# A change to a kernel

A Trainium2 kernel in Tile. Each change is traced through the code before it is run; then its result is given, and at the end why.

## The inputs

From the reference program:

~~~python
D_MODEL = 1024
BATCH = 1
SEQ = 128
DEPTH = 2
DEC_BATCH = 1
DEC_SEQ = 512
PAST_LEN = 256
GRID_W = 64
D_FF = 2816
N_MOD = 9
NORM_EPS = 1e-6
CHUNK = 128
D_SSM = 256
SSM_HEADS = 4
SSM_HEAD_DIM = 64
SSM_STATE = 128
SSM_GROUPS = 2
SSM_CONV = 3
SSM_CONV_CH = D_SSM + 2 * SSM_GROUPS * SSM_STATE
SSM_IN = D_SSM + SSM_CONV_CH + 2 * SSM_HEADS
D_HY = 256
HY_ORDER = 2
HY_CONV = 3
HY_BANDS = 16
HY_EMB = 1 + 2 * HY_BANDS
HY_HIDDEN = 64
HY_FAST_DECAY = 0.3
HY_SLOW_DECAY = 1.5
HY_TARGET = 1e-2
HY_IN = (HY_ORDER + 1) * D_HY
HY_FILT = 2 * HY_ORDER * D_HY
D_RET = 256
RET_HEADS = 4
RET_HEAD_DIM = 64
RET_IN = 4 * D_RET
ATT_HEADS = 4
ATT_KV_HEADS = 2
HEAD_DIM = 64
D_ATT = ATT_HEADS * HEAD_DIM
ATT_IN = D_ATT + 2 * ATT_KV_HEADS * HEAD_DIM
WINDOW = 128
ATT_BLOCK = 128
ROPE_BASE = 10000.0
D_MIX = D_SSM + D_HY + D_RET + D_ATT
D_IN = SSM_IN + HY_IN + RET_IN + ATT_IN
kernel_name = 'hybrid_ssd_hyena_retention_swa_prefix_trunk'
~~~

The reference program's inputs, by name, type and shape:

~~~text
x_prompt: float32 [1, 128, 1024]
x_sample: float32 [1, 512, 1024]
cache_k: float32 [1, 2, 256, 2, 64]
cache_v: float32 [1, 2, 256, 2, 64]
state_ssd: float32 [1, 2, 2, 4, 128, 64]
state_ret: float32 [1, 2, 2, 4, 64, 64]
c: float32 [1, 1024]
c_ctx: float32 [1024]
w_mod: float32 [2, 1024, 9216]
b_mod: float32 [2, 9216]
norm_w: float32 [2, 3, 1024]
ffn_w_in: float32 [2, 2, 1024, 5632]
ffn_w_out: float32 [2, 2, 2816, 1024]
mix_w_in: float32 [2, 1024, 3336]
mix_w_out: float32 [2, 1024, 1024]
ssd_conv_w: float32 [2, 3, 768]
ssd_conv_b: float32 [2, 768]
ssd_dt_bias: float32 [2, 2, 4]
ssd_a_log: float32 [2, 2, 4]
ssd_d: float32 [2, 4]
ssd_norm_w: float32 [2, 256]
hy_conv_w: float32 [2, 3, 768]
hy_conv_b: float32 [2, 768]
hy_w1: float32 [2, 33, 64]
hy_b1: float32 [2, 64]
hy_w2: float32 [2, 64, 64]
hy_b2: float32 [2, 64]
hy_w3: float32 [2, 64, 1024]
hy_freq: float32 [2, 64]
hy_bias: float32 [2, 2, 256]
ret_decay_logit: float32 [2, 2, 4]
ret_gn_w: float32 [2, 256]
attn_q_norm: float32 [2, 64]
attn_k_norm: float32 [2, 64]
attn_sink: float32 [2, 4]
~~~

## The kernel

This version passes the check below. Parts that the changes do not touch are left out, as marked.

~~~python
import math
from contextlib import ExitStack, contextmanager
import numpy as np
import concourse.bass as bass
import concourse.tile as tile
from concourse import mybir
from concourse.masks import make_identity
F32 = mybir.dt.float32
F32R = mybir.dt.float32r
AF = mybir.ActivationFunctionType
ALU = mybir.AluOpType
AX = mybir.AxisListType
PSUM = bass.MemoryType.PSUM
ADD, SUB, MUL, MAX, MIN, POW = ALU.add, ALU.subtract, ALU.mult, ALU.max, ALU.min, ALU.pow
NL = 2
# ... lines 16 to 22 stand in the diff
class PCols:
    def __init__(self):
        self.n = 0
        for name, w in (
            ("norm_w", 24), ("b_mod", 72), ("ssd_cw", 18), ("ssd_cb", 6), ("hy_cw", 18), ("hy_cb", 6),
            ("ssd_nw", 2), ("gn_w", 2), ("dt_bias", 1), ("hy_b1", 1), ("hy_b2", 1), ("hy_fr", 1),
            ("a_log", 8), ("d_skip", 4), ("sink", 4), ("dlog", 8), ("dlog2", 4),
        ):
            setattr(self, name, slice(self.n, self.n + w))
# ... lines 32 to 36 left out
class Trunk:
    def __init__(self, ctx, tc, I, O, tap=None):
        self.ctx, self.tc, self.nc, self.I, self.O = ctx, tc, tc.nc, I, O
        self.tap = tap or (lambda name, ap: None)
    def tt(self, out, a, b, op):
        self.nc.vector.tensor_tensor(out, a, b, op=op)
# ... lines 43 to 45 left out
        else:
            self.nc.vector.tensor_scalar(out, a, s1, s2, op0=op0, op1=op1)
    def stt(self, out, a, s, b, op0, op1):
        self.nc.vector.scalar_tensor_tensor(out, a, s, b, op0=op0, op1=op1)
    def act(self, out, in_, f, **k):
# ... lines 51 to 56 stand in the diff
        return self.nc.tensor.matmul(out, lhsT=lhsT, rhs=rhs, start=start, stop=stop, **k)
    def tr(self, out, in_):
        n = in_.shape[0]
        b = in_.base_partition()
        self.nc.tensor.transpose(out, in_, self.ident[b : b + n, b : b + n])
    def mx(self, *shape):
        self.turn = (self.turn + 1) % 5
        if self.wide and self.turn >= 3:
# ... lines 65 to 67 left out
        return self.shaped(t, shape)
    @staticmethod
    def shaped(t, shape):
        n = int(np.prod(shape))
        t = t[:, :n]
        if len(shape) == 2:
            t = t.rearrange("p (a b) -> p a b", a=shape[0])
        elif len(shape) == 3:
            t = t.rearrange("p (a b c) -> p a b c", a=shape[0], b=shape[1])
        elif len(shape) == 4:
            t = t.rearrange("p (a b c d) -> p a b c d", a=shape[0], b=shape[1], c=shape[2])
        return t
    def small(self, shape, tag, bufs=2, dt=F32):
        return self.sp.tile(shape, dt, tag=tag, name=tag, bufs=bufs)
    def rsqrt(self, out, in_, scale):
        n = in_.shape[0]
        w = int(np.prod(in_.shape[1:]))
        v = self.small([128, 8], "rsq", bufs=4)
        self.ts(v[:n, :w], in_, scale, MUL, EPS, ADD)
        self.nc.gpsimd.tensor_tensor(out, v[:n, :w], self.mhalf[:n, :w], op=POW)
    def setup(self):
        tc, nc, ctx, I = self.tc, self.nc, self.ctx, self.I
        pool = lambda name, bufs=1, **k: ctx.enter_context(tc.tile_pool(name=name, bufs=bufs, **k))
        self.cp = cp = pool("const")
        self.sp = pool("small", 2)
        self.wp = pool("w", 3)
        self.ringp = pool("ring", NB)
# ... lines 95 to 101 stand in the diff
        self.ones = cp.tile([128, 128], F32, name="ones")
        nc.gpsimd.memset(self.ones, 1.0)
        self.mhalf = cp.tile([128, 8], F32, name="mhalf")
        nc.gpsimd.memset(self.mhalf, -0.5)
        self.sel = cp.tile([128, 2], F32, name="sel")
# ... lines 107 to 113 stand in the diff
        for li in range(NL):
            t = cp.tile([128, PC.n], F32, name=f"par{li}")
# ... lines 116 to 126 stand in the diff
    def ring(self, name, n=640, dt=F32):
        return self.ringp.tile([128, n], dt, tag="ring", name=name)
    def xnew(self):
        t = [self.ring(f"x{m}") for m in range(8)]
# ... lines 131 to 142 left out
    def setup_mix(self, cp):
        I = self.I
        self.tri = cp.tile([128, 2, 128], F32, name="tri")
        self.dma(self.tri, I["tri"])
        self.amask = cp.tile([128, 640], F32, name="amask")
        self.dma(self.amask, I["amask"])
        self.rope = cp.tile([128, 2, 4, 64], F32, name="rope")
        self.dma(self.rope, I["rope"])
        self.lag = cp.tile([128, 2, 128], F32, name="lag")
        self.dma(self.lag, I["lag"])
        self.ramp = cp.tile([128, 4], F32, name="ramp")
        self.dma(self.ramp, I["ramp"])
    @contextmanager
    def tmp(self):
        with self.tc.tile_pool(name="tmp", bufs=2, side="right", reuse_waits="tile") as self.tp:
            yield
    def modulation_start(self, li, idx, pool, blocks=range(4)):
        pm = self.par[li]
        for cb in blocks:
            cb += 4 * idx
            ps = self.mx(256)
            for kh in range(2):
                raw = pool.tile([128, 1024], F32, tag="wms", name="wms", bufs=WMS)
                self.dma(raw, self.I["wmod"][cb, kh])
                for kt in range(4):
                    self.mm(ps[32 * kt : 32 * kt + 32, :], self.cs[:, kh * 4 + kt, :],
                            raw[:, kt * 256 : (kt + 1) * 256], start=kh == 0, stop=kh == 1)
            row = pool.tile([128, 256], F32, tag="modrow", name="modrow", bufs=2)
            self.acopy(row, ps)
# ... lines 172 to 175 left out
            self.tt(self.mod[li][:, 2 * cb : 2 * cb + 2, :], p2, b.unsqueeze(2).to_broadcast([128, 2, 2]), ADD)
            self.mod_finish(li, idx, 2 * cb - 8 * idx, 2)
    def mod_finish(self, li, idx, first, count):
        pm = self.par[li]
        m = self.mod[li][:, 8 * idx + first : 8 * idx + first + count, :]
        n, what = divmod(idx, 3)
        if what == 1:
            nw = pm[:, PC.norm_w][:, 8 * n + first : 8 * n + first + count].unsqueeze(2).to_broadcast([128, count, 2])
            self.stt(self.sc[li][:, n, first : first + count], m, 1.0, nw, ADD, MUL)
        elif what == 2:
            self.ts(self.gate[li][:, n, first : first + count], m, 1.0 if n == 1 else 0.5, MUL)
    def condb_start(self, pool):
        cb = pool.tile([128, 2, 1024], F32, name="condb", bufs=1)
        for j in range(4):
            row = self.ring("condrow")[:1, :512]
# ... lines 191 to 193 left out
            self.act(cb[:, j // 2, 512 * (j % 2) : 512 * (j % 2) + 512], ps, AF.Silu)
        return cb
    def modulation(self, todo, pool, tiles=range(8), bufs=2, pin=False, cb=None):
        nc = self.nc
        if cb is None:
            cb = pool.tile([128, 2, 1024], F32, name="condb", bufs=1)
            self.dma(cb, self.I["condb"])
            self.act(cb, cb, AF.Silu)
        for li, idx in todo:
            for mt in tiles:
                mt += 8 * idx
                raw = pool.tile([128, 1024], F32, tag="wm", name="wm", bufs=bufs)
                self.dma(raw, self.I["wmodT"][li, mt])
                for st in range(2):
                    junk = pool.tile([128, 1024], mybir.dt.bfloat16, tag="wmj", name="wmj", bufs=1)
                    i = self.modpiece(junk, raw, cb[:, st], self.mod[li][:, mt, st : st + 1])
                    if pin:
                        self.tc.keep_in_program_order(i)
                        if st == 0:
                            yield
                self.tt(self.mod[li][:, mt], self.mod[li][:, mt],
                        self.par[li][:, PC.b_mod][:, mt : mt + 1].to_broadcast([128, 2]), ADD)
                if idx % 3 == 1:
                    self.mod_finish(li, idx, mt - 8 * idx, 1)
                elif mt == 8 * idx + 7:
                    self.mod_finish(li, idx, 0, 8)
                yield
    def modpiece(self, junk, raw, cb, out):
        return self.nc.vector.tensor_tensor_reduce(junk, raw, cb, 1.0, 0.0, op0=MUL, op1=ADD, accum_out=out)
    def norm_stats(self, g, adder, pin):
        s = self.tp.tile([128, 320], F32, tag="nsum", name="nsum", bufs=2)
        for m in range(8):
            if m == 0:
                self.act(s, self.x[m][g], AF.Square)
            else:
                sq = self.tp.tile([128, 320], F32, tag="nt", name="nsq", bufs=2)
                self.act(sq, self.x[m][g], AF.Square)
                adder.tensor_tensor(s, s, sq, op=ADD)
        ps = self.mx(8)
        for j in range(5):
            i = self.mm(ps[:64, j : j + 1], s[:, 64 * j : 64 * j + 64], self.ones[:, 0:1])
            if pin:
                self.tc.keep_in_program_order(i)
        rs = self.small([64, 5], "nrs")
        self.rsqrt(rs, ps[:64, 0:5], 1.0 / 1024)
        dg = self.tp.tile([128, 320], F32, tag="nt", name="ndg", bufs=2)[:64].rearrange("p (a b) -> p a b", a=5)
        self.tt(dg, self.ident[:64, :64].unsqueeze(1).to_broadcast([64, 5, 64]),
                rs.unsqueeze(2).to_broadcast([64, 5, 64]), MUL)
# ... lines 242 to 247 stand in the diff
            m = j + 4 * i
            self.tt(t[:, i], self.x[m][g], pb, MUL)
            for a, b, st in GCOLS[g]:
                self.act(t[:, i, a:b], t[:, i, a:b], AF.Identity, scale=self.sc[li][:, n, m, st : st + 1],
                         bias=self.mod[li][:, 24 * n + m, st : st + 1])
        return t
# ... lines 254 to 287 stand in the diff
        self.tt(r[:, 1], r[:, 1], b(1, 1), ADD)
        self.split(self.T[0][:, j, 2], self.T[1][:, j, 2], r[:, 1])
    @contextmanager
    def factors(self):
        with self.tc.tile_pool(name="fac", bufs=1, side="left", reuse_waits="tile") as p:
            self.T = [p.tile([128, 4, 3, 320], F32R, name=f"t{q}") for q in "hl"]
            yield
    def rawload(self, src, n):
        raw = self.wp.tile([128, 1024], F32, tag="raw", name="raw", bufs=RB)[:, :n]
        self.dma(raw, src)
# ... lines 298 to 303 stand in the diff
            self.mm(ps, wh, h, start=k == 0, stop=False)
# ... lines 305 to 327 stand in the diff
            c = slice(512 * half + 128 * j, 512 * half + 128 * j + 128)
            k = {} if first else {"skip_group_check": True}
# ... lines 330 to 347 stand in the diff
        add = lambda o, a, b, op: nc.gpsimd.tensor_tensor(o, a, b, op=op)
        ab = self.wsplit(gate)
        add(sa[:, 0], a21, a11, SUB)
        add(sb[:, 0], a21, a22, ADD)
        add(sa[:, 1], sb[:, 0], a11, SUB)
        add(sb[:, 1], a12, sa[:, 1], SUB)
        new = lambda pool, tag, name: pool.tile([128, 512], F32, tag=tag, name=name)[:, :320]
# ... lines 355 to 361 stand in the diff
        self.product(A, ab, 0, "B11", True, False)
        p1 = copied(A, "p1")
        self.tt(sg[:, :320], B, p1, ADD)
        self.act(sg[:, :320], sg[:, :320], AF.Silu)
        wa = self.wsplit(sa.rearrange("p a b -> p (a b)"))
        self.product(C, wa, 0, "T3", True, False)
        p7 = copied(C, "p7")
        yield
        w4 = self.wsplit(a22)
# ... lines 371 to 374 left out
        self.tt(sg[:, :320], q, sg[:, :320], MUL)
        gh = self.ring("gh", 640, F32R)
        gl = self.ring("gl", 640, F32R)
        if halves:
            self.split(gh[:, :320], gl[:, :320], sg[:, :320])
        yield
        wb = self.wsplit(sb.rearrange("p a b -> p (a b)"))
        self.product(A, wb, 0, "T1", False, False)
        self.tt(p7, A, p7, ADD)
        yield
        self.product(A, wb, 1, "B22", False, True)
        self.act(sg[:, 320:], A, AF.Silu)
        self.tt(sg[:, 320:], p7, sg[:, 320:], MUL)
# ... lines 388 to 397 stand in the diff
            def finish(q):
                for _ in q:
                    pass
            def down(ff, nk):
                G, self.G = self.G[:nk], self.G[nk:]
                for m in range(8):
                    hi, lo = self.wload(I["ffnoutA"][li, w, m, :, ff * 128 : (ff + nk) * 128], nk * 128)
                    for g in range(2):
# ... lines 406 to 417 stand in the diff
                next(q)
                if prev is not None:
# ... lines 420 to 435 stand in the diff
                for m in range(8):
                    if g and m == NPOS:
                        next(done, None)
                    ps = self.mmp.tile([128, 512], F32, tag="mm", name="mm")[:, :320]
                    parts = []
                    for k in range(nk):
                        b, j = divmod(m * nk + k, 8)
                        parts.append((ws[b][0][:, j * 128 : (j + 1) * 128],
                                      ws[b][1][:, j * 128 : (j + 1) * 128]) + G[k][g])
                    self.mm3(ps, parts)
                    self.accumulate(li, n, m, g, ps)
                if g:
                    next(done, None)
# ... lines 449 to 454 stand in the diff
        self.ts(a, ps, b, ADD, fr, MUL)
        magic = 12582912.0
        self.ts(k, a, 1.0 / (2.0 * math.pi), MUL, magic, ADD)
        self.ts(k, k, magic, SUB)
        for c in TWO_PI:
            self.stt(a, k, -c, a, MUL, ADD)
        self.ts(a, a, 3.1415925, MIN, -3.1415925, MAX)
        self.act(a, a, AF.Sin)
    def load_tables(self, pool, names=("fe", "fo", "ie")):
        I = self.I
# ... lines 465 to 472 left out
    def filters(self, layers):
        nc, I = self.nc, self.I
        out = {}
        with self.tc.tile_pool(name="filt", bufs=1, reuse_waits="tile") as p:
# ... lines 477 to 487 left out
            for li in layers:
# ... lines 489 to 493 left out
                for L, f0 in ((512, 128), (128, 0)):
# ... lines 495 to 505 left out
                    for o in range(2):
# ... lines 507 to 509 left out
                        for t in range(nt):
                            if L == 512:
                                e, i = divmod(t, 2)
# ... lines 513 to 517 left out
                            hw = p.tile([128, 2, 256], F32, tag="hw", name="hw", bufs=1)
                            wt = win[:, t if L == 512 else 4]
                            self.tt(hw, ps, wt.unsqueeze(1).to_broadcast([128, 2, 256]), MUL)
                            if t == 0:
                                nc.vector.memset(hw[0:1, 1], 0.0)
                            self.tt(S[0][:, t], hw[:, 0], hw[:, 1], ADD)
                            self.tt(S[1][:, t], hw[:, 0], hw[:, 1], SUB)
                        if L == 512:
                            for c in range(2):
                                for kt in range(2):
# ... lines 528 to 534 left out
                                    self.act(ev, ps[:, 0], AF.Copy, scale=1.0 / 512)
                                    self.stt(kout[:, 0], ps[:, 1], 1.0 / 512, ev, MUL, ADD)
                                    if c == 0:
                                        self.stt(kout[:, 1], ps[:, 1], -1.0 / 512, ev, MUL, ADD)
                                    else:
                                        self.stt(kout[:, 1], ps[:, 1], 1.0 / 512, ev, MUL, SUB)
                                    for hc in range(2):
                                        self.dma(ks[o, hc, :, c, :, kt], kout[:, :, hc * 128 : hc * 128 + 128])
                        else:
                            ps = self.mx(2, 256)
                            for c in range(2):
                                self.mm(ps[:, c], tab["c"][:, c], S[c][:, 0])
                            kco = p.tile([128, 2, 256], F32, tag="kout", name="kco")
# ... lines 548 to 561 stand in the diff
        w = self.wload(self.I["mixin"][li, i], 1024)
# ... lines 563 to 570 stand in the diff
        if ncw < CACT[silu]:
            self.act(o, pad[:, 1:642], AF.Identity, scale=W(1), bias=pm[:, cb][:, ncw : ncw + 1])
        else:
            self.ts(o, pad[:, 1:642], W(1), MUL, pm[:, cb][:, ncw : ncw + 1], ADD)
        self.stt(o, pad[:, 0:641], W(0), o, MUL, ADD)
        self.stt(o, pad[:, 2:643], W(2), o, MUL, ADD)
        if silu:
            self.act(o, o, AF.Silu)
        return u
    def hyena(self, li, U, ks, kc):
        nc = self.nc
        Y = U[2]
        with self.tc.tile_pool(name="hy", bufs=1, side=SIDES["hy"], reuse_waits="tile") as p:
            tab = self.load_tables(p)
            for o in range(2):
# ... lines 586 to 589 left out
                self.acopy(vt, pt.rearrange("p a b -> p (a b)"))
# ... lines 591 to 598 left out
                self.tt(y[:, 0], t[:, 0], t[:, 1], SUB)
# ... lines 600 to 609 left out
            for o in range(2):
                for h in range(2):
# ... lines 612 to 617 left out
                    self.acopy(vt, pt)
# ... lines 619 to 621 left out
                    for c in range(2):
# ... lines 623 to 629 left out
                        self.acopy(ev, pf[:, 0])
# ... lines 631 to 654 left out
                    xg = U[1 + o][h][:, 129:641].rearrange("p (s two) -> p two s", two=2)
# ... lines 656 to 672 left out
    def ssd(self, li, UZ, UX, UB, UC, dtw):
        nc, I, O, pm = self.nc, self.I, self.O, self.par[li]
        Y = UZ
        with self.tc.tile_pool(name="ssd", bufs=1, side=SIDES["ssd"], reuse_waits="tile") as p:
# ... lines 677 to 752 left out
            def out1(c):
# ... lines 754 to 757 left out
                EE = []
# ... lines 759 to 771 left out
                M = EE[0]
# ... lines 773 to 814 left out
            st = {}
# ... lines 816 to 821 left out
    def retention(self, li, UQ, UK, UV, UG):
        nc, I, O, pm = self.nc, self.I, self.O, self.par[li]
        Y = UG
        with self.tc.tile_pool(name="ret", bufs=1, side=SIDES["ret"], reuse_waits="tile") as p:
# ... lines 826 to 878 left out
            def out1(c):
                o = 128 * c
                M = sm([128, 2, 2, 128], "M", 2)
# ... lines 882 to 927 left out
            st = {}
# ... lines 929 to 934 left out
    def attention(self, li, UQ, UK, UV):
        nc, I, O, pm = self.nc, self.I, self.O, self.par[li]
        Y = UQ
        with self.tc.tile_pool(name="att", bufs=1, side=SIDES["att"], reuse_waits="tile") as p:
# ... lines 939 to 987 left out
            def scores(c):
# ... lines 989 to 993 left out
                lo, hi = 128 * blocks[0][0], 128 * blocks[-1][0] + 128
                h1 = min(hi, 512)
                mx = self.small([128, 4], "amx")
                sums = self.small([128, 4], "asum", 3)
                mx2 = self.small([128, 4], "amx2")
                sc = [sm([128, 640], "sc", SCB) for h in range(4)]
                for h in range(4):
# ... lines 1001 to 1014 left out
                    if hi > 512:
                        right = self.mx(128)
                        self.mm(right, lhs, kT[rows, o + 128 : o + 256])
                        nc.vector.tensor_tensor_reduce(sc[h][:, 512:640], right, self.amask[:, 512:640], 0.125, NEG,
                                                       op0=ADD, op1=MAX, accum_out=mx2[:, h : h + 1])
                if hi > 512:
                    self.tt(mx, mx, mx2, MAX)
                self.tt(mx, mx, pm[:, PC.sink], MAX)
                neg = self.small([128, 4], "aneg")
                self.ts(neg, mx, -1.0, MUL)
                es = self.small([128, 4], "aes")
                self.tt(es, pm[:, PC.sink], neg, ADD)
                for h in range(4):
                    self.act(sc[h][:, lo:hi], sc[h][:, lo:hi], AF.Exp, bias=neg[:, h : h + 1], accum_out=sums[:, h : h + 1])
                self.act(es, es, AF.Exp)
                self.tt(sums, sums, es, ADD)
                nc.vector.reciprocal(sums, sums)
                return sc, sums, blocks
            def values(c, sc, sums, blocks):
# ... lines 1034 to 1037 left out
                for h in range(4):
# ... lines 1039 to 1041 left out
                    for i in range(n1):
                        b = blocks[i][0]
                        self.tr(p1[:, i], sc[h][:, 128 * b : 128 * b + 128])
                    if h % 2:
                        self.acopy(pT[:, 0:n1], p1)
                    else:
                        nc.vector.tensor_copy(pT[:, 0:n1], p1)
                    if nb > 4:
                        p2 = self.mx(128)
                        b = blocks[4][0]
                        self.tr(p2, sc[h][:, 128 * b : 128 * b + 128])
                        self.acopy(pT[:, 4], p2)
                    for i, (_, src) in enumerate(blocks):
# ... lines 1055 to 1057 left out
                self.tt(ov, po, sums.unsqueeze(2).to_broadcast([128, 4, 64]), MUL)
# ... lines 1059 to 1062 left out
                for h in range(2):
                    self.acopy(Y[h][:, o : o + 128], pt[:, h])
# ... lines 1065 to 1070 left out
            for c in range(5):
                st = scores(c)
                if prev is not None:
                    values(c - 1, *prev)
                prev = st
            values(4, *prev)
        return Y
# ... lines 1078 to 1086 stand in the diff
            self.mix_out(li, Y, after_group)
            self.fac = ctx.pop_all()
    def mixers(self, li, kern):
        I = self.I
        if FPOS[li] == 2:
            kern.update(self.filters([li]))
        hy = [[self.conv_unit(li, 2 * j + h, PC.hy_cw, PC.hy_cb, 2 * j + h, False) for h in range(2)] for j in range(3)]
        if FPOS[li] == 3:
            kern.update(self.filters([li]))
        YH = self.hyena(li, hy, *kern[li])
        Y = list(YH)
        for name in ORDER:
            if name == "ssd":
                UZ = [self.mix_unit(li, 6 + h, AF.Silu) for h in range(2)]
# ... lines 1101 to 1109 stand in the diff
                ur = [self.mix_unit(li, 14 + j, AF.Silu if j >= 6 else AF.Identity) for j in range(8)]
                y = self.retention(li, ur[0:2], ur[2:4], ur[4:6], ur[6:8])
            else:
                ua = [self.mix_unit(li, 22 + j) for j in range(4)]
                y = self.attention(li, ua[0:2], ua[2], ua[3])
            for h in range(2):
                self.tap(f"y{name}_{li}_{h}", y[h][:, 0:640])
            Y += y
        return Y
    def mix_out(self, li, Y, after_group):
        I = self.I
        def split(k):
            off = 1 if k < 2 else 0
            for g in range(2):
                for a, b, st in GCOLS[g]:
                    o = 320 * g + a + (off if st else 0)
                    src = Y[k][:, o : o + b - a]
                    self.acopy(self.hh[k][g][:, a:b], src)
                    self.tt(self.hl[k][g][:, a:b], src, self.hh[k][g][:, a:b].bitcast(F32), SUB)
        self.xnew()
        self.xload(self.xd, XB)
        for part, ks in enumerate(MPARTS[:-1]):
            for k in ks:
                split(k)
            nk = len(ks)
            per = max(1, 8 // nk)
            for b in range(8 // per):
                hi, lo = self.wload(I[f"mixout{part}"][li, b], per * nk * 128)
                for m in range(per):
                    for g in range(2):
                        ps = self.mmp.tile([128, 512], F32, tag="mm", name="mm")[:, :320]
                        self.mm3(ps, [(hi[:, j * 128 : (j + 1) * 128], lo[:, j * 128 : (j + 1) * 128],
                                       self.hh[k][g], self.hl[k][g]) for j, k in enumerate(ks, m * nk)])
                        self.accumulate(li, 1, per * b + m, g, ps)
        for k in MPARTS[-1]:
            split(k)
        with self.tmp():
            ws = [self.wload(I[f"mixout{len(MPARTS) - 1}"][li, b], 1024) for b in range(2)]
            for g in range(2):
                for m in range(8):
                    if g and m == NPOS:
                        next(done, None)
                    ps = self.mmp.tile([128, 512], F32, tag="mm", name="mm")[:, :320]
                    parts = []
                    for k in range(2):
                        b, j = divmod(m * 2 + k, 8)
                        parts.append((ws[b][0][:, j * 128 : (j + 1) * 128], ws[b][1][:, j * 128 : (j + 1) * 128],
                                      self.hh[6 + k][g], self.hl[6 + k][g]))
                    self.mm3(ps, parts)
                    self.accumulate(li, 1, m, g, ps)
                if g:
                    next(done, None)
# ... lines 1162 to 1167 stand in the diff
    def run(self):
        self.setup()
        with self.tc.tile_pool(name="start", bufs=2, side="right", reuse_waits="tile") as p, self.tmp():
            nc = self.nc
            cb = self.condb_start(p)
            self.xload(self.I["xT"])
            norms = [self.norm(0, 0, g, nc.vector, True) for g in range(2)]
            scale = self.modulation([(0, 1)], p, tiles=range(4, 8), bufs=SMB, cb=cb)
            shift = self.modulation([(0, 0)], p, tiles=range(2 * SPE, 8), bufs=SMB, cb=cb)
            for j in range(2 + SPE):
                self.modulation_start(0, 1 if j < 2 else 0, p, range(j % 2, j % 2 + 1) if j < 4 else range(j - 2, j - 1))
                for gen in (scale, scale) if j < 2 else (shift,):
                    next(gen, None)
                for g in range(2):
                    if j == SORD[g] or j == SORD[2 + g]:
# ... lines 1183 to 1211 stand in the diff
            self.mix(li, kern, n2)
# ... lines 1213 to 1247 stand in the diff
    c = np.ascontiguousarray
    r = {}
    x = np.concatenate([a["x_prompt"][0], a["x_sample"][0]], axis=0)
    r["xT"] = c(x.T.reshape(8, 128, 640))
# ... lines 1252 to 1259 left out
    r["ffnin"] = c(w.transpose(0, 1, 5, 4, 3, 2, 6).reshape(NL, 2, 44, 128, 1024))
    w = a["ffn_w_out"].reshape(NL, 2, 22, 128, 8, 128).transpose(0, 1, 4, 3, 2, 5)
    r["ffnoutA"] = c(w[:, :, :, :, :KMAIN].reshape(NL, 2, 8, 128, KMAIN * 128))
    w = w[:, :, :, :, KMAIN:].transpose(0, 1, 2, 4, 3, 5).reshape(NL, 2, 3, 8, 128, 128)
    r["ffnoutB"] = c(w.transpose(0, 1, 2, 4, 3, 5).reshape(NL, 2, 3, 128, 1024))
# ... lines 1265 to 1275 left out
    for part, ks in enumerate(MPARTS):
# ... lines 1277 to 1321 left out
    up = (i[:, None] <= i[None, :]).astype(f)
    r["tri"] = c(np.stack([up, up.T], axis=1))
    left = np.where(i[None, :] >= i[:, None], 0, NEG).astype(f)
    right = np.where(i[None, :] <= i[:, None], 0, NEG).astype(f)
# ... lines 1326 to 1360 left out
    ws = wins[1].reshape(256, 2, 256).transpose(1, 0, 2).reshape(4, 128, 256)
# ... lines 1362 to 1367 left out
def build(tc, I, O, tap=None):
    with ExitStack() as ctx:
        Trunk(ctx, tc, I, O, tap).run()
def kernel(**inputs):
# ... lines 1372 to 1375 left out
    I = {k: nc.dram_tensor(f"in_{k}", v.shape, mybir.dt.from_np(v.dtype), kind="ExternalInput").ap()
# ... lines 1377 to 1386 left out
~~~

## The check

Each version is built for the chip and then run in the instruction-level simulator with its race detector on. The run must end, and the outputs must be finite and agree with the reference within bounds. A version can fail by a data race, a semaphore race, a deadlock, NaN or inf, wrong values, a read of memory that it has not written, or a refusal by the build. The simulator fills memory that was never written with NaN and refuses most reads of bytes that still belong to an earlier tile. Tile gives a tile its slot at its first write; tiles of one tag take their slots in the order in which the code first writes them, while other ready work may be reordered; a deadlock over slots is found when the kernel is built. The race detector takes semaphore waits and drains, with what follows from them, as order. Queue order serves between TensorE's matmuls and transposes, except in the row-tile case below; on another engine it does not order a compute instruction's write after an earlier compute instruction's read, whatever the distance. It also counts as data races, when nothing orders them, two engines on one PSUM bank and 32-partition quadrant, reads included; two matmuls from different row tiles of one tiling mode into one bank and quadrant; and two Pool instructions in which different Q7 cores both read or both write the same 16 partitions, the cores being counted from each operand's start partition. A wait on an engine's compute instruction covers its earlier compute instructions. Most reads of SBUF or PSUM bytes last written under another tensor's name are refused, padding included.

## Change 1, to the kernel above

~~~diff
--- before.py
+++ after.py
@@ -16,7 +16,7 @@
 EPS = 1e-6
 NEG = -1.0e30
 GCOLS = ((0, 128, 0), (128, 320, 1)), ((0, 320, 1),)
-FFN_CHUNKS = (4, 4, 4, 4, 3, 3)
+FFN_CHUNKS = (5, 5, 5, 4, 3), (4, 4, 4, 4, 3, 3)
 KMAIN = 19
 def coff(c):
     return 0 if c == 0 else 129 + 128 * (c - 1)
@@ -51,6 +51,11 @@
         self.nc.scalar.activation(out, in_, f, **k)
     def acopy(self, out, in_):
         self.nc.scalar.copy(out, in_)
+    def ccopy(self, out, in_):
+        if CGACT:
+            self.acopy(out, in_)
+        else:
+            self.nc.vector.tensor_copy(out, in_)
     def dma(self, out, in_):
         self.nc.sync.dma_start(out=out, in_=in_)
     def mm(self, out, lhsT, rhs, start=True, stop=True, **k):
@@ -95,7 +100,7 @@
         self.mmp = pool("mmp", 3, space=PSUM)
         self.xtp = pool("xtp", 2, space=PSUM)
         self.mxp = pool("mxp", 3, space=PSUM)
-        self.turn, self.wide = 0, False
+        self.turn, self.wide = 0, True
         self.drp = pool("dr", 1, space=bass.MemoryType.DRAM)
         self.ident = cp.tile([128, 128], F32, name="ident")
         make_identity(nc, self.ident)
@@ -107,7 +112,7 @@
         self.dma(self.sel, I["sel"])
         cond = cp.tile([128, 8, 2], F32, name="cond")
         self.dma(cond, I["cond"])
-        self.cs = cp.tile([128, 8, 32], F32, name="cs")
+        self.cs = self.ring("cs")[:, :256].rearrange("p (a b) -> p a b", a=8)
         nc.gpsimd.memset(self.cs, 0.0)
         self.act(self.cs[:, :, 0:2], cond, AF.Silu)
         self.par = []
@@ -116,11 +121,8 @@
             self.dma(t, I["par"][li])
             self.par.append(t)
         self.xnew()
-        self.H0 = [cp.tile([128, 4, 2, 320], F32R, name=f"h0{p}") for p in "hl"]
-        self.HX = [cp.tile([128, 4, 320], F32R, name=f"hx{p}") for p in "hl"]
-        self.H3 = [cp.tile([128, 4, 320], F32R, name=f"h3{p}") for p in "hl"]
-        self.hh, self.hl = ([[self.H0[p][:, m % 4, m // 4], (self.HX, self.H3)[m // 4][p][:, m % 4]] for m in range(8)]
-                            for p in range(2))
+        self.hw = [[cp.tile([128, 8, 322 if g == 0 else 320], F32R, name=f"h{p}{g}") for g in range(2)] for p in "hl"]
+        self.hh, self.hl = ([[self.hw[p][g][:, m, 0:320] for g in range(2)] for m in range(8)] for p in range(2))
         self.mod = [cp.tile([128, 72, 2], F32, name=f"mod{li}") for li in range(NL)]
         self.sc = [cp.tile([128, 3, 8, 2], F32, name=f"sc{li}") for li in range(NL)]
         self.gate = [cp.tile([128, 3, 8, 2], F32, name=f"gate{li}") for li in range(NL)]
@@ -242,6 +244,21 @@
         pb = self.mx(320)
         self.mm(pb, self.ones[:64, :], dg.rearrange("p a b -> p (a b)"))
         return pb
+    def shifts(self, li, n):
+        sh = self.mod[li][:, 24 * n : 24 * n + 8, :]
+        self.acopy(self.hw[0][0][:, :, 320:322], sh)
+        self.tt(self.hw[1][0][:, :, 320:322], sh, self.hw[0][0][:, :, 320:322].bitcast(F32), SUB)
+    def norm(self, li, n, g, adder=None, pin=False):
+        pb = self.norm_stats(g, adder or self.nc.gpsimd, pin)
+        yield
+        for m in range(0, 8, 2):
+            t = self.ring("nx").rearrange("p (a b) -> p a b", a=2)
+            for i in range(2):
+                for a, b, st in GCOLS[g]:
+                    self.stt(t[:, i, a:b], self.x[m + i][g][:, a:b], self.sc[li][:, n, m + i, st : st + 1], pb[:, a:b], MUL, MUL)
+            hi = self.hw[0][g][:, m : m + 2, 0:320]
+            self.acopy(hi, t)
+            self.tt(self.hw[1][g][:, m : m + 2, 0:320], t, hi.bitcast(F32), SUB)
     def normed(self, li, n, g, j, pb):
         t = self.ring("hb").rearrange("p (a b) -> p a b", a=2)
         for i in range(2):
@@ -254,34 +271,24 @@
     def split(self, hi, lo, t):
         self.acopy(hi, t)
         self.tt(lo, t, hi.bitcast(F32), SUB)
-    def norm(self, li, n, g, adder=None, pin=False):
-        pb = self.norm_stats(g, adder or self.nc.gpsimd, pin)
+    def norm7(self, li, n, g):
+        pb = self.norm_stats(g, self.nc.gpsimd, False)
         yield
-        kept = []
         for j in range(4):
             t = self.normed(li, n, g, j, pb)
-            if g == 0:
-                self.split(self.H0[0][:, j], self.H0[1][:, j], t)
-            else:
-                if n == 1:
-                    self.split(self.HX[0][:, j], self.HX[1][:, j], t[:, 0])
-                self.split(self.H3[0][:, j], self.H3[1][:, j], t[:, 1])
-                if n != 1:
-                    kept.append(t)
-                    if not pin:
-                        self.sums(j, t)
-        if pin and g:
-            yield
-            for j in range(4):
-                self.sums(j, kept[j])
+            for i in range(2):
+                if not (g and i == 0):
+                    self.split(self.hh[j + 4 * i][g], self.hl[j + 4 * i][g], t[:, i])
+            if g:
+                self.sums(j, t)
     def sums(self, j, t):
-        b = lambda p, i: self.H0[p][:, j, i].bitcast(F32)
+        b = lambda p, i: (self.hh, self.hl)[p][j + 4 * i][0].bitcast(F32)
         q = self.ring("hq").rearrange("p (a b) -> p a b", a=2)
         r = self.ring("hr").rearrange("p (a b) -> p a b", a=2)
         self.tt(r[:, 0], t[:, 0], b(0, 0), SUB)
         self.tt(r[:, 0], r[:, 0], b(1, 0), SUB)
         self.tt(q[:, 0], t[:, 0], t[:, 1], SUB)
-        self.split(self.HX[0][:, j], self.HX[1][:, j], r[:, 0])
+        self.split(self.hh[j][1], self.hl[j][1], r[:, 0])
         self.tt(q[:, 1], t[:, 1], r[:, 0], SUB)
         self.split(self.T[0][:, j, 0:2], self.T[1][:, j, 0:2], q)
         self.tt(r[:, 1], b(0, 1), q[:, 1], SUB)
@@ -298,6 +305,13 @@
         return raw
     def wload(self, src, n):
         return self.wsplit(self.rawload(src, n))
+    def wsplit(self, t):
+        n = int(np.prod(t.shape[1:]))
+        hi = self.wp.tile([128, 1024], F32R, tag="hi", name="hi", bufs=WB)[:, :n]
+        lo = self.wp.tile([128, 1024], F32R, tag="lo", name="lo", bufs=WB)[:, :n]
+        self.acopy(hi, t)
+        self.tt(lo, t, hi.bitcast(F32), SUB)
+        return hi, lo
     def mm3(self, ps, parts):
         last = len(parts) - 1
         for k, (wh, wl, h, l) in enumerate(parts):
@@ -305,23 +319,16 @@
             self.mm(ps, wh, l, start=False, stop=False)
             self.mm(ps, wl, h, start=False, stop=k == last)
     def unit(self, w, g, M=128):
-        ps = self.mmp.tile([128, 512], F32, tag="mm", name="mm")[:M, :320]
+        n = 322 if g == 0 else 320
+        ps = self.mmp.tile([128, 512], F32, tag="mm", name="mm")[:M, :n]
         hi, lo = w
         self.mm3(ps, [(hi[:, k * M : (k + 1) * M], lo[:, k * M : (k + 1) * M],
-                       self.hh[k][g], self.hl[k][g]) for k in range(8)])
+                       self.hw[0][g][:, k, :n], self.hw[1][g][:, k, :n]) for k in range(8)])
         return ps
-    def wsplit(self, t):
-        n = int(np.prod(t.shape[1:]))
-        hi = self.wp.tile([128, 1024], F32R, tag="hi", name="hi", bufs=WB)[:, :n]
-        lo = self.wp.tile([128, 1024], F32R, tag="lo", name="lo", bufs=WB)[:, :n]
-        self.acopy(hi, t)
-        self.tt(lo, t, hi.bitcast(F32), SUB)
-        return hi, lo
     def factor(self, which):
-        if which in ("B11", "B21"):
-            return [[self.H0[p][:, j, which == "B21"] for p in range(2)] for j in range(4)]
-        if which in ("B22", "T1"):
-            return [[(self.H3 if which == "B22" else self.HX)[p][:, j] for p in range(2)] for j in range(4)]
+        if which in ("B11", "B21", "B22", "T1"):
+            o, g = {"B11": (0, 0), "B21": (4, 0), "T1": (0, 1), "B22": (4, 1)}[which]
+            return [(self.hh[j + o][g], self.hl[j + o][g]) for j in range(4)]
         return [[self.T[p][:, j, ("T3", "T2", "T4").index(which)] for p in range(2)] for j in range(4)]
     def product(self, ps, w, half, which, first, last):
         for j, (h, l) in enumerate(self.factor(which)):
@@ -330,18 +337,81 @@
             self.mm(ps, w[0][:, c], h, start=first and j == 0, stop=False, **k)
             self.mm(ps, w[0][:, c], l, start=False, stop=False, **k)
             self.mm(ps, w[1][:, c], h, start=False, stop=j == 3, **k)
-    def accumulate2(self, li, n, m, g, ps, mp):
-        t = mp.tile([128, 320], F32, tag="cp", name="xg", bufs=4)
-        for a, b, st in GCOLS[g]:
-            self.act(t[:, a:b], ps[:, a:b], AF.Identity, scale=self.gate[li][:, n, m, st : st + 1])
-        self.nc.gpsimd.tensor_tensor(self.x[m][g], self.x[m][g], t, op=ADD)
     def accumulate(self, li, n, m, g, ps):
         for a, b, st in GCOLS[g]:
             xs = self.x[m][g][:, a:b]
             self.stt(xs, ps[:, a:b], self.gate[li][:, n, m, st : st + 1], xs, MUL, ADD)
-    def quad(self, li, w, f, sp, mp, halves, ahead=None):
+    def ffn(self, li, w, todo, rate, after_group, ahead=()):
+        I, n = self.I, 2 * w
+        ff = 0
+        with self.tc.tile_pool(name="ffn", bufs=2, side="right", reuse_waits="tile") as mp, self.tmp(), \
+                self.tc.tile_pool(name="mods", bufs=1, side="right", reuse_waits="tile") as modp:
+            mods = self.modulation(todo, modp, bufs=MBUF, pin=PIN) if todo else iter(())
+            credit = 0.0
+            for ci, nk in enumerate(FFN_CHUNKS[0]):
+                G = []
+                for f in range(ff, ff + nk):
+                    wg, wu = (ahead[i] if 2 * f + i < len(ahead) else self.wload(I["ffnin"][li, w, 2 * f + i], 1024)
+                              for i in range(2))
+                    gh = self.ring("gh", 640, F32R)
+                    gl = self.ring("gl", 640, F32R)
+                    for g in range(2):
+                        c = slice(320 * g, 320 * g + 320)
+                        pg = self.unit(wg, g)
+                        if g == 0:
+                            cg = mp.tile([128, 2, 2], F32, tag="cg", name="cg", bufs=3)
+                            self.ccopy(cg[:, 0], pg[:, 320:322])
+                        t = mp.tile([128, 320], F32, tag="sg", name="sg", bufs=3)
+                        for a, b, st in GCOLS[g]:
+                            self.act(t[:, a:b], pg[:, a:b], AF.Silu, bias=cg[:, 0, st : st + 1])
+                        pu = self.unit(wu, g)
+                        if g == 0:
+                            self.ccopy(cg[:, 1], pu[:, 320:322])
+                        p = mp.tile([128, 320], F32, tag="gu", name="gu")
+                        for a, b, st in GCOLS[g]:
+                            self.stt(p[:, a:b], pu[:, a:b], cg[:, 1, st : st + 1], t[:, a:b], ADD, MUL)
+                        self.acopy(gh[:, c], p)
+                        self.tt(gl[:, c], p, gh[:, c].bitcast(F32), SUB)
+                        credit += 2.0 if ci == 0 else rate
+                        while credit >= 1.0:
+                            next(mods, None)
+                            credit -= 1.0
+                    G.append([(gh[:, 320 * g : 320 * g + 320], gl[:, 320 * g : 320 * g + 320]) for g in range(2)])
+                if ci == len(FFN_CHUNKS[0]) - 1:
+                    for _ in mods:
+                        pass
+                if ci < len(FFN_CHUNKS[0]) - 1:
+                    for m in range(8):
+                        hi, lo = self.wload(I["ffnoutA"][li, w, m, :, ff * 128 : (ff + nk) * 128], nk * 128)
+                        for g in range(2):
+                            ps = self.mmp.tile([128, 512], F32, tag="mm", name="mm")[:, :320]
+                            self.mm3(ps, [(hi[:, k * 128 : (k + 1) * 128], lo[:, k * 128 : (k + 1) * 128]) + G[k][g]
+                                          for k in range(nk)])
+                            self.accumulate(li, n, m, g, ps)
+                        next(mods, None)
+                else:
+                    ws = [self.wload(I["ffnoutB"][li, w, b], 1024) for b in range(3)]
+                    for g in range(2):
+                        for m in range(8):
+                            if g and m == NPOS:
+                                next(done, None)
+                            ps = self.mmp.tile([128, 512], F32, tag="mm", name="mm")[:, :320]
+                            parts = []
+                            for k in range(nk):
+                                b, j = divmod(m * nk + k, 8)
+                                parts.append((ws[b][0][:, j * 128 : (j + 1) * 128],
+                                              ws[b][1][:, j * 128 : (j + 1) * 128]) + G[k][g])
+                            self.mm3(ps, parts)
+                            self.accumulate(li, n, m, g, ps)
+                        if g:
+                            next(done, None)
+                        done = after_group(g)
+                        next(done, None)
+                    next(done, None)
+                ff += nk
+    def quad(self, li, w, f, sp, mp, halves):
         nc = self.nc
-        gate, up = ahead or (self.rawload(self.I["ffnin"][li, w, 2 * f + i], 1024) for i in range(2))
+        gate, up = (self.rawload(self.I["ffnin"][li, w, 2 * f + i], 1024) for i in range(2))
         a11, a12, a21, a22 = gate[:, :512], gate[:, 512:], up[:, :512], up[:, 512:]
         sa = sp.tile([128, 2, 512], F32, tag="sa", name="sa", bufs=1)
         sb = sp.tile([128, 2, 512], F32, tag="sb", name="sb", bufs=SB)
@@ -355,7 +425,7 @@
         A, B, C = new(self.mmp, "mm", "mm"), new(self.xtp, "xt", "mb"), new(self.xtp, "xt", "mc")
         sg = mp.tile([128, 640], F32, tag="sg", name="sg", bufs=2)
         def copied(ps, name):
-            t = mp.tile([128, 320], F32, tag="cp", name=name, bufs=4)
+            t = mp.tile([128, 320], F32, tag="cp", name=name, bufs=CB)
             self.acopy(t, ps)
             return t
         self.product(B, ab, 1, "B21", True, True)
@@ -388,10 +458,11 @@
         o = 320 if halves else 0
         self.split(gh[:, o:], gl[:, o:], sg[:, o:])
         self.G.append([(gh[:, 320 * g : 320 * g + 320], gl[:, 320 * g : 320 * g + 320]) for g in range(2)])
-    def ffn(self, li, w, todo, rate, after_group, ahead=()):
+    def ffn7(self, li, w, todo, rate, after_group):
         I, n = self.I, 2 * w
         pool = lambda name: self.tc.tile_pool(name=name, bufs=2, side="right", reuse_waits="tile")
         with pool("ws") as sp, pool("ffn") as mp, pool("mods") as modp, self.tmp():
+            self.wide = False
             mods = self.modulation(todo, modp, bufs=MBUF, pin=PIN) if todo else iter(())
             credit = 0.0
             self.G = []
@@ -406,12 +477,12 @@
                         ps = self.mmp.tile([128, 512], F32, tag="mm", name="mm")[:, :320]
                         self.mm3(ps, [(hi[:, k * 128 : (k + 1) * 128], lo[:, k * 128 : (k + 1) * 128]) + G[k][g]
                                       for k in range(nk)])
-                        self.accumulate2(li, n, m, g, ps, mp)
+                        self.accumulate(li, n, m, g, ps)
                     next(mods, None)
-            ends = [sum(FFN_CHUNKS[: i + 1]) for i in range(len(FFN_CHUNKS))]
+            ends = [sum(FFN_CHUNKS[1][: i + 1]) for i in range(len(FFN_CHUNKS[1]))]
             prev = None
             for f in range(22):
-                q = self.quad(li, w, f, sp, mp, f == 21, ahead if f == 0 else None)
+                q = self.quad(li, w, f, sp, mp, f == 21)
                 next(q)
                 if prev is not None:
                     next(prev)
@@ -420,16 +491,16 @@
                     finish(prev)
                     if f in ends:
                         ci = ends.index(f)
-                        down(f - FFN_CHUNKS[ci], FFN_CHUNKS[ci])
+                        down(f - FFN_CHUNKS[1][ci], FFN_CHUNKS[1][ci])
                 prev = q
-                credit += 4.0 if f < FFN_CHUNKS[0] else 2.0 * rate
+                credit += rate
                 while credit >= 1.0:
                     next(mods, None)
                     credit -= 1.0
             finish(prev)
             for _ in mods:
                 pass
-            nk = FFN_CHUNKS[-1]
+            nk = FFN_CHUNKS[1][-1]
             ws = [self.wload(I["ffnoutB"][li, w, b], 1024) for b in range(3)]
             G = self.G
             for g in range(2):
@@ -449,6 +520,7 @@
                 done = after_group(g)
                 next(done, None)
             next(done, None)
+            self.wide = True
     def sin(self, pool, a, ps, b, fr):
         n, L = a.shape
         k = pool.tile([64, 512], F32, tag="sk", name="sk")[:, :L]
@@ -548,14 +620,17 @@
                             self.act(kco, ps, AF.Copy, scale=1.0 / 128)
                             self.dma(kc[o], kco)
         return out
-    def evacuate(self, ps, g, out, func=AF.Identity, apart=False):
-        for a, b in ((0, 128), (128, 320)) if apart and g == 0 else ((0, 320),):
-            self.act(out(320 * g + a, 320 * g + b), ps[:, a:b], func)
+    def evacuate(self, ps, g, out, cg, func=AF.Identity):
+        if g == 0:
+            self.ccopy(cg, ps[:, 320:322])
+        for a, b, st in GCOLS[g]:
+            self.act(out(320 * g + a, 320 * g + b), ps[:, a:b], func, bias=cg[:, st : st + 1])
     def mix_unit(self, li, i, func=AF.Identity):
         w = self.wload(self.I["mixin"][li, i], 1024)
         u = self.ring(f"u{i}", 644)
+        cg = self.small([128, 2], "ucg", 4)
         for g in range(2):
-            self.evacuate(self.unit(w, g), g, lambda a, b: u[:, a:b], func)
+            self.evacuate(self.unit(w, g), g, lambda a, b: u[:, a:b], cg, func)
         return u
     def conv_unit(self, li, i, cw, cb, ncw, silu):
         pm = self.par[li]
@@ -563,8 +638,9 @@
         pad = self.ring("pad", 644)
         for z in (0, 129, 642):
             self.nc.gpsimd.memset(pad[:, z : z + 1], 0.0)
+        cg = self.small([128, 2], "ucg", 4)
         for g in range(2):
-            self.evacuate(self.unit(w, g), g, lambda a, b: pad[:, a + 1 + (a >= 128) : b + 1 + (a >= 128)], apart=True)
+            self.evacuate(self.unit(w, g), g, lambda a, b: pad[:, a + 1 + (a >= 128) : b + 1 + (a >= 128)], cg)
         W = lambda k: pm[:, cw][:, 3 * ncw + k : 3 * ncw + k + 1]
         u = self.ring(f"u{i}", 644)
         o = u[:, 0:641]
@@ -1078,9 +1154,7 @@
     def mix(self, li, kern, after_group):
         with self.tc.tile_pool(name="mixc", bufs=1, side="left", reuse_waits="tile") as p:
             self.setup_mix(p)
-            self.wide = True
             Y = self.mixers(li, kern)
-            self.wide = False
         with ExitStack() as ctx:
             self.fac = ctx
             ctx.enter_context(self.factors())
@@ -1101,9 +1175,10 @@
                 sc = [self.conv_unit(li, 8 + j, PC.ssd_cw, PC.ssd_cb, j, True) for j in range(6)]
                 w = self.wload(I["mixdt"][li], 64)
                 dtw = []
+                cg = self.small([128, 2], "ucg", 4)[:8]
                 for g in range(2):
                     d = self.ring("dtw")[:8]
-                    self.evacuate(self.unit(w, g, M=8), g, lambda a, b: d[:, a - 320 * g : b - 320 * g])
+                    self.evacuate(self.unit(w, g, M=8), g, lambda a, b: d[:, a - 320 * g : b - 320 * g], cg)
                     dtw.append(d[:, :320])
                 y = self.ssd(li, UZ, sc[0:2], sc[2:4], sc[4:6], dtw)
             elif name == "ret":
@@ -1162,6 +1237,11 @@
                 done = after_group(g)
                 next(done, None)
             next(done, None)
+    @contextmanager
+    def factors(self):
+        with self.tc.tile_pool(name="fac", bufs=1, side="left", reuse_waits="tile") as p:
+            self.T = [p.tile([128, 4, 3, 320], F32R, name=f"t{q}") for q in "hl"]
+            yield
     def store(self, g):
         for m in range(8):
             self.dma(self.O["yT"][m, :, g * 320 : (g + 1) * 320], self.x[m][g])
@@ -1183,29 +1263,32 @@
                         next(norms[g], None)
             for _ in shift:
                 pass
-            ahead = [self.rawload(self.I["ffnin"][0, 0, i], 1024) for i in range(2)]
+            self.shifts(0, 0)
+            ahead = [self.wload(self.I["ffnin"][0, 0, i], 1024) for i in range(2)]
             for n in norms:
                 next(n, None)
-        self.fac = ExitStack()
-        self.fac.enter_context(self.factors())
-        next(norms[1], None)
         kern = self.filters([0]) if FPOS[0] == 0 else {}
         todo = [[(0, i) for i in range(2, TSPLIT[0])], [(0, i) for i in range(TSPLIT[0], 9)] + [(1, i) for i in range(TSPLIT[1])],
                 [(1, i) for i in range(TSPLIT[1], TSPLIT[2])], [(1, i) for i in range(TSPLIT[2], 9)]]
         for li in range(NL):
             def n1(g):
+                if g == 0:
+                    self.shifts(li, 1)
                 yield from self.norm(li, 1, g)
                 self.xspill(li, g)
             def n2(g):
-                yield from self.norm(li, 2, g)
+                yield from self.norm7(li, 2, g)
             def n3(g):
                 if li + 1 < NL:
+                    if g == 0:
+                        self.shifts(li + 1, 0)
                     yield from self.norm(li + 1, 0, g)
                 else:
                     self.store(g)
                     yield
+            if li and FPOS[1] == 0:
+                kern.update(self.filters([li]))
             self.ffn(li, 0, todo[2 * li], RATES[2 * li], n1, () if li else ahead)
-            self.fac.close()
             for m in range(8):
                 for g in range(2):
                     self.tap(f"x1_{li}_{m}_{g}", self.x[m][g])
@@ -1213,35 +1296,34 @@
             for m in range(8):
                 for g in range(2):
                     self.tap(f"x2_{li}_{m}_{g}", self.x[m][g])
-            if li + 1 < NL:
-                if FPOS[1] == 0:
-                    kern.update(self.filters([li + 1]))
-            self.ffn(li, 1, todo[2 * li + 1], RATES[2 * li + 1], n3)
-        self.fac.close()
+            self.ffn7(li, 1, todo[2 * li + 1], RATES[2 * li + 1], n3)
+            self.fac.close()
 ORDER = ("ssd", "att", "ret")
 SIDES = {"hy": "left", "ssd": "right", "ret": "left", "att": "right"}
 XB = False
 MPARTS = (0, 1, 2, 3, 4, 5), (6, 7)
-FPOS = (2, 2)
+FPOS = (0, 0)
 ALAG = 2
 RLAG = 1
 SLAG = 1
-MBUF = 3
+SB = 2
+CB = 3
+CGACT = True
+MBUF = 2
 NPOS = 8
-TSPLIT = 8, 3, 8
-RATES = 1.5, 1.0, 1.0, 1.0
+TSPLIT = 9, 2, 8
+RATES = 1.9, 1.5, 1.0, 1.5
 PIN = True
 WB = 3
 EACT = 1
 RB = 3
-SB = 2
-WMS = 5
-SMB = 3
+WMS = 6
+SMB = 4
 SPE = 4
 CACT = 0, 0
-SORD = 0, 0, 9, 9
+SORD = 0, 0, 2, 9
 SCB = 8
-NB = 18
+NB = 20
 def prepare(inp):
     a = {k: np.asarray(v) for k, v in inp.items()}
     f = np.float32
~~~

### Trace

1. Hunks, in order.
- `FFN_CHUNKS` becomes two tuples; new `ccopy`; `self.wide` starts True, so `mx` may also use `xtp`.
- `cs` moves to a ring tile; `H0/HX/H3` become `hw` tiles of 8×322 and 8×320 columns, with `hh/hl` as views.
- New `shifts` and `norm` (scale only); the old norm becomes `norm7`; `sums` and `factor` are re-indexed.
- `unit` streams 322 columns for g=0; `accumulate2` is removed; a plain `ffn` is added and the quad version becomes `ffn7`, with a new credit line.
- `evacuate`, `mix_unit`, `conv_unit` and `mixdt` gain a bias tile `cg`. `factors` is defined a second time, with the same lines, and is closed at each layer's end.
- `run` calls `shifts`; constants change (`TSPLIT`, `RATES`, `SORD`, `NB`, `FPOS` and others).

2. `cs` in the ring. `memset(self.cs, 0.0)` writes all 256 columns that `modulation_start` reads through `self.cs[:, kh * 4 + kt, :]`, so no other name's bytes are read. Its slot stays held up to j=5. The start holds eight x tiles plus `cs`, leaving 11 of `NB = 20` for `condrow` and `nx`. That suffices.

3. `wide` at the start: can two held `pb` tiles fill `xtp`? Each `norm_stats` calls `mx(8)` then `mx(320)`, both norms at j=0, so the two `pb` turns differ by 2 modulo 5. Turns 3 and 4 differ by 1, so at most one `pb` sits in `xtp`, and at most two of three in `mxp`. A slot always remains. In `ffn7`, tag "xt" is used by `quad`, and `self.wide = False` covers it.

4. Who writes columns 320:322 of `hw[.][0]` before `unit`? `self.shifts(0, 0)` comes after the j loop. With `SPE = 4`, j=2..5 run blocks 0..3 of idx 0, so `mod[0][:, 0:8]` is complete; `range(8, 8)` leaves the shift generator empty. `n1` calls `shifts(li, 1)` at g=0, and `n3` calls `shifts(li + 1, 0)`. `quad` reads only 0:320 views. Closed by those calls.

5. `sc` before `norm`. j=0,1 run idx 1 blocks 0 and 1 (tiles 0..3), and four `next(scale)` run tiles 4..7, each with `mod_finish` before its yield. g=0 resumes at j=2, after all eight. Ordered in the code.

6. Operands. `stt(t, x, sc, pb)` has one PSUM tensor, within VectorE's limit as the Trainium skill's PSUM page states it. `ccopy` reads two fp32 PSUM columns on ScalarE into SBUF, legal. 322 fp32 columns are 1288 bytes, inside one 2 KiB bank. `hw` takes 2·(8·322+8·320)·4 = 41088 bytes against 40960 before, while `cs` frees 1024. The ring and start pools also grow; the full total cannot be formed from the printed lines.

7. Ring and weight slots in `ffn`. A chunk of 5 holds ten `gh/gl` tiles beside eight x tiles: 18 of 20. The chunk's down-projection precedes the next chunk's third tile in code order, so slots come free. The final `ws` takes three `hi` and three `lo` slots of `WB = 3`, and the norms call no `wload`. No cycle appears.

8. The gates are written by a generator as the ffn proceeds. Is each written before `accumulate` reads it? With `pin=PIN` True, each mt yields twice, once after `st == 0` and once at its end. An idx of eight mt therefore takes 16 `next` calls. For a gate (`idx % 3 == 2`) the only write is `elif mt == 8 * idx + 7: self.mod_finish(li, idx, 0, 8)`, executed in the sixteenth call.

9. Plain `ffn`: `credit += 2.0 if ci == 0 else rate`, ten (f, g) trips in chunk 0, gives 20 calls before the first `accumulate`. `todo[0]` starts with (0,2) and `todo[2]` with (1,2), so `gate[li][:, 0]` is written at call 16 of 20. Mixer gates (idx 5) are in the same lists, drained by `for _ in mods` before `n1`. These hold.

10. `ffn7`, layer 0: `TSPLIT[0] = 9` puts (0,8) in `todo[0]`, so `gate[0][:, 2]` is complete before `ffn7` starts. `todo[1]` is (1,0),(1,1), drained before `n3` uses them.

11. `ffn7`, layer 1: `TSPLIT[2] = 8`, so `todo[2]` is (1,2)..(1,7) and `todo[3]` is `[(1, 8)]`. By `divmod(8, 3)` = (2, 2), its `mod_finish` is the writer of `gate[1][:, 2]`. The new line is `credit += rate` with `RATES[3] = 1.5`; the old one was `4.0 if f < FFN_CHUNKS[0]`, in its chunk-0 trips 4·4 = 16 calls.
Run by hand: f=0 credit 1.5, one call, 0.5 left; f=1 2.0, two calls, 0 left; f=2 1.5, one call; f=3 2.0, two calls. Six calls in all.

12. At f=4, `ends` (4, 8, 12, 16, 19, 22) contains 4, and `down(0, 4)` comes before that trip's credit. m=0 runs `self.accumulate(li, n, m, g, ps)` with n = 2, reading `self.gate[li][:, n, m, st : st + 1]` after six calls. The loop's own `next(mods, None)` adds one per m: m=7 reads after 13 calls, and 14 have run at its end. All eight m read before call 16. The calls between, `next(q)`, `next(prev)` and `finish(prev)`, drive only the quad generators.

13. Could something else have filled the gate? It is a tile of the `const` pool, `cp.tile([128, 3, 8, 2], ...)`, and its allocation is the last printed line of setup before `ring`, with no memset. Slices n=0 and n=1 were written earlier, so the tile has its slot and the build has no reason to object. Tile derives dependencies from the code's order, so the later write becomes a write after the read and not a race. Slice n=2 still holds the simulator's NaN fill.

14. Consequence: `stt(xs, ps, gate, xs, MUL, ADD)` multiplies the down-projection by NaN and adds it to x. All eight x tiles, both groups, become NaN; later accumulations keep it, and `store(g)` sends it to `yT`.

15. Remaining places. `sums` reads `hh[j+4i][0]`, written by `norm7` at g=0. `cg` in `evacuate` is written at g=0 and reused at g=1 in the same unit. `T` is written through `factors`, open from mix to the layer's end. These close.

16. Weighing: the early gate read follows from fixed counts in the code, so it occurs on every schedule. Space is the only other open matter, and nothing printed shows an overflow. The forecast is that the build succeeds and NaN enters x in layer 1's second ffn and reaches the output.

Verdict before the run: it produces NaN or inf (chance of passing: 4 in 100).

### Result

The version read memory that it had not written, or went out of bounds.

~~~text
RuntimeError: Attempt to read data for sbuf tensor gate1_115 (id: 31) accessed memory that's uninitialized
~~~

## Trying a fix

Steps 11 to 13 found this fault. In the message, gate1 is `self.gate[1]`; 115 and id 31 only identify its tensor. The unwritten part is slice n=2. The repair must supply 16 calls before `down(0, 4)`, so chunk 0 needs its faster credit back.

~~~diff
--- before.py
+++ after.py
@@ -494,5 +494,5 @@
                         down(f - FFN_CHUNKS[1][ci], FFN_CHUNKS[1][ci])
                 prev = q
-                credit += rate
+                credit += 4.0 if f < FFN_CHUNKS[1][0] else rate
                 while credit >= 1.0:
                     next(mods, None)
~~~

Trips f=0 to 3 each add 4.0, giving 16 calls, and the sixteenth runs `mod_finish` for (1, 8) before f=4 reaches `down(0, 4)`. Layer 0 only draws its 32 calls earlier. No tile is added and the pinned order stays consistent with `MBUF = 2`. The remaining risk is a fault in the last ffn or in the output values that the stopped run hid. Chance of passing: 88 in 100.

The patched version passed the check.

The pass confirms that the gate's write now precedes the first `down` in `ffn7`; the patched version was not run on a chip. It cures the fault by putting the write before the read in program order, giving up only the slower credit in chunk 0. "The repair must supply 16 calls before `down(0, 4)`" is too strict: `TSPLIT[2] = 9` also shows in the code as a place to mend, since `ffn` drains `todo[2]` before `ffn7` starts.

## Why change 1 failed

The deciding rule is that a value must be written earlier in program order than its read: Tile derives its waits from that order, so it cannot put a later write first. The code gives the order. Before the change `TSPLIT[2]` was 8 as well, and `4.0 if f < FFN_CHUNKS[0]` supplied the 16 calls before the first `down`. A chip would be harmed too: leftover bytes would scale the product added to x (not run).

The trace in hindsight. The cause was right, but the predicted ending was not: the simulator refused the read itself. Steps 11 and 12 decided it, and their counts stand when redone. Step 14 is false in "All eight x tiles, both groups, become NaN", because the run stopped at the unwritten read. Step 16 is false likewise in its forecast that NaN enters x and "reaches the output". Step 6's open space total is settled as far as the build goes, and steps 3 and 7, on slots, left no deadlock that the build found. The failing run did not reach what follows the read; the patched version ran to its end and passed.

To carry over. When a change alters how many steps of an interleaved generator run before a consumer, count the `next` calls up to the first read of each value it writes, per layer and split. Expect the simulator to refuse the unwritten read directly.
